# A change to a kernel

A Trainium2 kernel in Tile. Each change is traced through the code before it is run; then its result is given, and at the end why.

## The inputs

From the reference program:

~~~python
D_MODEL = 1024
BATCH = 1
SEQ = 512
DEPTH = 1
MEM_LEN = 256
ML_HEADS = 4
ML_DQK = 64
ML_DV = 128
ML_CONV = 4
ML_CHUNK = 64
ML_W = ML_HEADS * ML_DV
ML_QK_W = 2 * ML_HEADS * ML_DQK
RW_HEADS = 8
RW_DH = 64
RW_W = RW_HEADS * RW_DH
RW_DECAY_LORA = 64
RW_AAA_LORA = 64
RW_GATE_LORA = 128
RW_IN_W = 3 * RW_W + RW_DECAY_LORA + RW_AAA_LORA + RW_GATE_LORA
RW_SIZES = (RW_W, RW_W, RW_W, RW_DECAY_LORA, RW_AAA_LORA, RW_GATE_LORA)
RW_GN_EPS = 64e-5
CA_HEADS = 4
CA_DH = 128
CA_W = CA_HEADS * CA_DH
N_BRANCH = 3
IN_SIZES = (ML_QK_W, ML_W, ML_W, ML_HEADS, ML_HEADS, RW_IN_W, CA_W, N_BRANCH * D_MODEL)
D_IN = sum(IN_SIZES)
N_EXPERTS = 32
TOP_K = 4
D_FF = 1024
SWIGLU_LIMIT = 7.0
SWIGLU_ALPHA = 1.702
MOE_BLOCK = 128
DN_ALPHA = (2 * DEPTH) ** 0.25
DN_BETA = (8 * DEPTH) ** -0.25
LN_EPS = 1e-5
kernel_name = 'hybrid_mlstm_rwkv7_xattn_moe_deepnorm'
~~~

The reference program's inputs, by name, type and shape:

~~~text
x: float32 [1, 512, 1024]
mem: float32 [1, 256, 1024]
ln_in_g: float32 [1024]
ln_in_b: float32 [1024]
mem_ln_g: float32 [1024]
mem_ln_b: float32 [1024]
w_in: float32 [1, 1024, 6920]
ml_conv_w: float32 [1, 4, 512]
ml_conv_b: float32 [1, 512]
ml_ig_b: float32 [1, 4]
ml_fg_b: float32 [1, 4]
ml_norm_g: float32 [1, 512]
rw_mu: float32 [1, 1792]
rw_w0: float32 [1, 512]
rw_w_up: float32 [1, 64, 512]
rw_a0: float32 [1, 512]
rw_a_up: float32 [1, 64, 512]
rw_g_up: float32 [1, 128, 512]
rw_kk: float32 [1, 512]
rw_ka: float32 [1, 512]
rw_rk: float32 [1, 8, 64]
rw_ln_g: float32 [1, 512]
rw_ln_b: float32 [1, 512]
ca_w_kv: float32 [1, 1024, 1024]
gate_b: float32 [1, 3072]
w_br_ml: float32 [1, 512, 1024]
w_br_rw: float32 [1, 512, 1024]
w_br_ca: float32 [1, 512, 1024]
w_o: float32 [1, 1024, 1024]
ln1_g: float32 [1, 1024]
ln1_b: float32 [1, 1024]
router_w: float32 [1, 1024, 32]
router_b: float32 [1, 32]
w_gu: float32 [1, 32, 1024, 2048]
b_gu: float32 [1, 32, 2048]
w_dn: float32 [1, 32, 1024, 1024]
b_dn: float32 [1, 32, 1024]
ln2_g: float32 [1, 1024]
ln2_b: float32 [1, 1024]
~~~

## The kernel

This version passes the check below. Parts that the changes do not touch are left out, as marked.

~~~python
from contextlib import ExitStack
import numpy as np
import concourse.bass as bass
import concourse.bacc as bacc
import concourse.tile as tile
from concourse import mybir
from concourse._compat import with_exitstack
from concourse.bass_utils import run_bass_kernel_spmd
from concourse.masks import make_identity
F32 = mybir.dt.float32
F32R = mybir.dt.float32r
I32 = mybir.dt.int32
U32 = mybir.dt.uint32
AF = mybir.ActivationFunctionType
OP = mybir.AluOpType
# ... lines 16 to 22 left out
NE = 32
DFF = 1024
P = 128
# ... lines 26 to 46 left out
def kernel_fn(ctx, tc, A, out, dbg=None, upto=99):
    nc = tc.nc
    V, G, SC, PE = nc.vector, nc.gpsimd, nc.scalar, nc.tensor
# ... lines 50 to 52 left out
    wr = ctx.enter_context(tc.tile_pool(name="wr", bufs=1, side="right"))
    wrs = ctx.enter_context(ExitStack())
    sp = wrs.enter_context(tc.tile_pool(name="sp", bufs=1, side="right"))
    psum = ctx.enter_context(tc.tile_pool(name="psum", bufs=1, space=PSUM))
# ... lines 57 to 65 left out
    def split(H, L, src):
        act(H, src, AF.Copy)
        V.tensor_tensor(L, src, H.bitcast(F32), op=OP.subtract)
# ... lines 69 to 80 left out
    def params(eng, names):
        for n, c in PARAMS:
            if n in names:
                o = POFF[n] - (0 if n in first else 32)
                eng.dma_start(pin[n not in first][o:o + c, :], flat(A[n]).rearrange("(r c) -> r c", c=P))
# ... lines 86 to 91 left out
    G.memset(ones, 1.0)
    mhalf = const.tile([P, 16], F32, name="mhalf")
    G.memset(mhalf, -0.5)
    ident = const.tile([P, P], F32, name="ident")
    make_identity(nc, ident)
    def rsq(o, var, eps, n):
        G.tensor_scalar(o, var, eps, None, op0=OP.add)
        G.tensor_tensor(o, o, mhalf[:, 0:n], op=OP.pow)
# ... lines 100 to 108 left out
    def ln_hat(dst, src, s):
        V.tensor_scalar(dst, src, s[0], s[1], op0=OP.subtract, op1=OP.mult)
# ... lines 111 to 114 left out
    G.iota(idx_pm, pattern=[[1, P]], base=0, channel_multiplier=-1, allow_small_or_imprecise_dtypes=True)
    pcol = const.tile([P, 1], F32, name="pcol")
    G.iota(pcol, pattern=[[0, 1]], base=0, channel_multiplier=1, allow_small_or_imprecise_dtypes=True)
    frow = const.tile([P, P], F32, name="frow")
    G.iota(frow, pattern=[[1, P]], base=0, channel_multiplier=0, allow_small_or_imprecise_dtypes=True)
    def pv(name, i=0, n=1):
        return par[:, POFF[name] + i:POFF[name] + i + n]
    class Order:
# ... lines 123 to 125 left out
        def spawn(self, *gens):
            for g in gens:
                self.live.append([g, self.now])
# ... lines 129 to 182 left out
    def bcast(t, ap, eng=nc.gpsimd):
        n = ap.shape[-1]
        eng.dma_start(t, bass.AP(tensor=ap.tensor, offset=ap.offset, ap=[[0, P], [1, n]]))
# ... lines 186 to 198 left out
    def unit(name, src, c0, x, evac, n=S, ready=yes, K=D):
        kt = K // P
        w = 1024 // kt
        def load():
            raw = wr.tile([P, kt, w], F32, name="wraw", tag="wraw", bufs=WB)
            nc.sync.dma_start(raw, src[:, c0:c0 + w].rearrange("(k p) c -> p k c", p=P))
            return raw
        def prep():
            raw = early.pop(name, None)
            raw = load() if raw is None else raw
            H = wr.tile([P, kt, w], F32R, name="wH", tag="wH", bufs=2)
            L = wr.tile([P, kt, w], F32R, name="wL", tag="wL", bufs=2)
            split(H, L, raw)
            return H, L
        def go(u):
            H, L = u["w"]
            xx = x()
            for q in range(0, w, P):
                ps = mmps()
                for k in range(kt):
                    m3(ps[:, 0:n], (H[:, k, q:q + P], L[:, k, q:q + P]),
# ... lines 220 to 227 left out
        S_.units.append(dict(name=name, prep=prep, run=go, ready=ready, load=load))
# ... lines 229 to 231 left out
    WB, RB, LH, LL = 3, (10, 10, 1), 3, 2
# ... lines 233 to 245 left out
    def ln_T(tiles, dst, g, b, k):
# ... lines 247 to 253 left out
        V.tensor_tensor(dst[1][:, k, :], f[:, 0:n], dst[0][:, k, :].bitcast(F32), op=OP.subtract)
# ... lines 255 to 257 left out
    before = const.tile([P, P], F32, name="before")
# ... lines 259 to 271 left out
        V.tensor_scalar(before, idx_pm, 0.0, None, op0=OP.is_gt)
        V.tensor_scalar(cum, idx_pm, 0.0, None, op0=OP.is_ge)
        pmod = const.tile([P, 1], F32, name="pmod")
        V.tensor_scalar(pmod, pcol, 64.0, -64.0, op0=OP.is_ge, op1=OP.mult)
        V.tensor_tensor(pmod, pmod, pcol, op=OP.add)
# ... lines 277 to 280 left out
        V.tensor_scalar(pdiv, pcol, 64.0, None, op0=OP.is_ge)
# ... lines 282 to 284 left out
    def ln_x():
        yield LX[0]
        s = []
        for i, t in enumerate(xin):
            mu, rs = ln_stats(t, ld)
            nm = ld.tile([P, 1], F32, name="nm", tag="nm", bufs=4)
            G.tensor_scalar(nm, mu, rs, -1.0, op0=OP.mult, op1=OP.mult)
            s.append((t, rs, nm))
# ... lines 293 to 308 left out
        for i in (2, 0, 3, 1):
            e = V if i < 2 else G
# ... lines 311 to 376 left out
    G.memset(fgb, 0.0)
# ... lines 378 to 380 left out
    G.memset(ZT, 0.0)
# ... lines 382 to 391 left out
    for i in range(2):
        G.memset(shs[i][:, 0:1], 0.0)
        G.memset(ws[i][:, :, 0:1], 0.0)
# ... lines 395 to 408 left out
    G.memset(oneh, 0.0)
    G.memset(oneh[:, :, 0:1], 1.0)
# ... lines 411 to 460 left out
        V.tensor_tensor(kn, kn, a, op=OP.mult)
# ... lines 462 to 465 left out
        V.tensor_tensor(k, k, a, op=OP.mult)
# ... lines 467 to 495 left out
    def ev_conv(j):
        def ev(ps, _):
            xp = sp.tile([P, S + 3], F32, name="xp", tag="xp")
            G.memset(xp[:, 0:3], 0.0)
# ... lines 500 to 545 left out
    def ml_gates(gr):
# ... lines 547 to 558 left out
        V.tensor_scalar(den, y, 2.0, None, op0=OP.add)
        V.reciprocal(den, den)
        V.tensor_tensor(z, y, den, op=OP.mult)
        V.tensor_tensor(z2, z, z, op=OP.mult)
# ... lines 563 to 567 left out
        V.tensor_tensor(sr, sr, z, op=OP.mult)
        V.scalar_tensor_tensor(lf, f, 0.0, sr, op0=OP.min, op1=OP.subtract)
# ... lines 570 to 577 left out
        V.tensor_tensor(at_, ig, Bt, op=OP.subtract)
# ... lines 579 to 594 left out
    S_.units.append(dict(name="ifg", prep=gate_prep, run=gate_run, ready=yes))
# ... lines 596 to 614 left out
    def branch(b, w, q):
        def ev(ps, jj):
            j = 2 * q + jj
            g = gts.pop((b, j), None)
# ... lines 619 to 647 left out
    def inverse():
# ... lines 649 to 662 left out
        for j in range(31):
# ... lines 664 to 667 left out
            V.tensor_tensor(X[:, j + 1:32, 0:m], X[:, j + 1:32, 0:m], o, op=OP.subtract)
# ... lines 669 to 705 left out
    def ca_scores(hd, ps):
        for i in range(4):
# ... lines 708 to 717 left out
            ps.append(p)
# ... lines 719 to 827 left out
    def normed(i, ops):
# ... lines 829 to 840 left out
        V.tensor_tensor(on, on, mv[:, :, 0:1].to_broadcast([P, 8, 64]), op=OP.subtract)
        V.tensor_tensor(on, on, rs.unsqueeze(2).to_broadcast([P, 8, 64]), op=OP.mult)
# ... lines 843 to 849 left out
    def states():
        St = None
        for c in range(8):
# ... lines 853 to 856 left out
            SM, UV, QKt, RT, MT = ch.pop(c)
# ... lines 858 to 916 left out
    lg, posm, msum = (rt.tile([P, 4, NE], F32, name=n) for n in ("lg", "posm", "msum"))
    mask = [rt.tile([P, NE], F32, name=f"mask{i}") for i in range(2)]
# ... lines 919 to 924 left out
    info = rt.tile([P, 4, NE, 4], F32R, name="info")
    G.memset(info.bitcast(F32), 0.0)
    for i in range(4):
        V.tensor_scalar(info[:, i, :, 0], ones[:, 0:NE], pcol, i * P + 0.0, op0=OP.add, op1=OP.add)
    rwt = rt.tile([P, 8, NE], F32, name="rwt")
    c0 = rt.tile([P, NE], F32, name="c0")
    c1 = rt.tile([P, NE], F32, name="c1")
    x1_d = dram.tile([S + 1, D], F32, name="x1_d")
    acc_d = dram.tile([S + 1 + P, D], F32, name="acc_d")
    def load(b, src):
        h, ts = htile(), []
        for j in range(4):
            ts.append(spt())
# ... lines 938 to 951 left out
    def ml_weights(hd, W):
# ... lines 953 to 955 left out
        for i in range(4):
# ... lines 957 to 960 left out
            V.tensor_scalar(e[:, t0:], mb[:, t0:], at_[:, i, hd:hd + 1], 0.0, op0=OP.subtract, op1=OP.max)
# ... lines 962 to 964 left out
            G.affine_select(W[:, w0:w0 + P], W[:, w0:w0 + P], pattern=[[1, P]], compare_op=OP.is_ge,
                            fill=0.0, base=0, channel_multiplier=-1)
            yield 0.7
    def ml_out(hd, W, hn):
# ... lines 969 to 971 left out
        of = mq.tile([P, 4, P], F32, name="of", tag="of", bufs=1)
# ... lines 973 to 989 left out
        for t in range(4):
            V.tensor_scalar(hn[:, t, :], of[:, t, :], mv[:, t, 0:1], c[:, 3, t:t + 1], op0=OP.subtract, op1=OP.mult)
# ... lines 992 to 1000 left out
    def ml():
# ... lines 1002 to 1010 left out
        for n in range(6):
# ... lines 1012 to 1014 left out
            if 0 <= n - 1 < 4:
                hns[n - 1] = mq.tile([P, 4, P], F32, name="hn", tag="hn", bufs=2)
                yield from ml_out(n - 1, Ws.pop(n - 1), hns[n - 1])
            if n - 2 >= 0:
# ... lines 1019 to 1021 left out
                yield from ml_end(n - 2, hns.pop(n - 2), h)
        hs[0] = h
        flags["h0"] = 1
    def router():
# ... lines 1026 to 1029 left out
        G.memset(z, 0.0)
# ... lines 1031 to 1036 left out
        wb = sp.tile([P, 8, NE], F32, name="wb")
        for o, n in ((wb, "ln1_b"), (rwt, "ln1_g")):
            V.tensor_tensor(o, rwt, pv(n, 0, 8).unsqueeze(2).to_broadcast([P, 8, NE]), op=OP.mult)
        yield 4.0
        tp = tps()
        for o, w in ((tp[:, 0:NE], wb), (tp[:, 64:64 + NE], rwt)):
            for k in range(8):
                mm(o, ones, w[:, k, :], start=k == 0, stop=k == 7)
        V.tensor_tensor(c0, c0, tp[:, 0:NE], op=OP.add)
        V.tensor_scalar(c1, tp[:, 64:64 + NE], -1.0, None, op0=OP.mult)
# ... lines 1047 to 1055 left out
    def wo_unit(n, q):
        def prep():
            raw = wr.tile([P, 8, P], F32, name="wraw", tag="wraw", bufs=WB)
            c = n * 512 + q * P
            nc.sync.dma_start(raw, A["w_o"][0][:, c:c + P].rearrange("(k p) c -> p k c", p=P))
            split(wo[n][0][:, :, q * P:(q + 1) * P], wo[n][1][:, :, q * P:(q + 1) * P], raw)
        S_.units.append(dict(name=f"wo{n}{q}", prep=prep, run=lambda u: iter(()), ready=yes))
# ... lines 1063 to 1092 left out
    def ring(n, side="right"):
        p = ctx.enter_context(tc.tile_pool(name=f"ring{n}", bufs=1, side=side))
        return [p.tile([P, D], F32, name=f"raw{n}{i}") for i in range(RB[n])]
    def source(it, j):
        if it[0] == "G":
# ... lines 1098 to 1102 left out
    def fetch():
        src = source(*todo.pop(0))
        n = src.shape[0] // P
        raw = slots.pop(0)
        slots.append(raw)
        raw = raw.rearrange("p (k c) -> p k c", k=n)
        nc.sync.dma_start(raw, src.rearrange("(k p) c -> p k c", p=P))
        raws.append(raw)
# ... lines 1111 to 1114 left out
    def expert_plan():
        jobs = [dict(wgu=A["w_gu"][0, e], wdn=A["w_dn"][0, e]) for e in range(NE)]
        plan = []
        for e in range(NE + 1):
            job, last = jobs[e] if e < NE else None, jobs[e - 1] if e else None
            g = [("G", job, n, b) for n in range(4) for b in range(2)] if job else []
            if e == 0:
                plan += g[0:1] + [("E",)] + g[1:5] + [("F",)] + g[5:7]
            else:
                plan += g[0:2] + [("T", last)] + g[2:3]
                plan += [("D", last, q) for q in range(4)] + ([("Y",)] if e == NE - 1 else []) + g[3:7]
            plan += [("S", e + 2)] + ([("R",)] if e == 1 else []) + ([("X", jobs[e + 1])] if e + 1 < NE else []) + g[7:] + [("I", e + 2)]
# ... lines 1127 to 1149 left out
    def add_half(i, n):
        h = xrs[i][:, n * 512:(n + 1) * 512]
        V.scalar_tensor_tensor(h, h, ALPHA, wps.pop((i, n)), op0=OP.mult, op1=OP.add)
# ... lines 1153 to 1165 left out
    def logits(i, ks=range(8)):
# ... lines 1167 to 1169 left out
        for k in ks:
            PE.matmul(ps[:, 0:NE], hT[i % 2][:, k, :], rwt[:, k, :], start=k == 0, stop=k == 7)
    def choose(i):
        l = lg[:, i, :]
        V.scalar_tensor_tensor(l, c1, mvs[i][:, 0:1], wps.pop(("l", i))[:, 0:NE], op0=OP.mult, op1=OP.add)
        V.scalar_tensor_tensor(l, l, rss[i], c0, op0=OP.mult, op1=OP.add)
# ... lines 1176 to 1178 left out
        V.tensor_tensor(gt4[:, i, :], v8[:, i, 0:4], v8[:, i, 0:1].to_broadcast([P, 4]), op=OP.subtract)
        act(gt4[:, i, :], gt4[:, i, :], AF.Exp, accum_out=gs[:, i:i + 1])
        oh = ohs[i] = late.tile([P, 4, NE], F32, name="oh", tag="oh", bufs=4)
        V.tensor_tensor(oh, frow[:, 0:NE].unsqueeze(1).to_broadcast([P, 4, NE]),
                        ixf[:, i, :].unsqueeze(2).to_broadcast([P, 4, NE]), op=OP.is_equal)
        V.tensor_reduce(mask[i % 2], oh.rearrange("p j e -> p e j"), axis=AX.X, op=OP.add)
    def places(i):
        o = cps[:, i * NE:(i + 1) * NE]
        PE.matmul(o, before, mask[i % 2], start=True, stop=i == 0)
        if i:
            PE.matmul(o, ones, msum[:, i - 1, :], start=False, stop=True)
            V.tensor_tensor(msum[:, i, :], msum[:, i - 1, :], mask[i % 2], op=OP.add)
        else:
            V.tensor_copy(msum[:, 0, :], mask[0])
        V.scalar_tensor_tensor(posm[:, i, :], o, 1.0, mask[i % 2], op0=OP.add, op1=OP.mult)
        V.tensor_scalar(posm[:, i, :], posm[:, i, :], -1.0, None, op0=OP.add)
    def gates(i, eng=G):
        oh = ohs.pop(i)
        V.reciprocal(gs[:, i:i + 1], gs[:, i:i + 1])
        eng.tensor_scalar(gt4[:, i, :], gt4[:, i, :], gs[:, i:i + 1], 1.0 / ALPHA, op0=OP.mult, op1=OP.mult)
        eng.tensor_tensor(oh, oh, gt4[:, i, :].unsqueeze(2).to_broadcast([P, 4, NE]), op=OP.mult)
        eng.tensor_tensor(oh[:, 0:2, :], oh[:, 0:2, :], oh[:, 2:4, :], op=OP.add)
        eng.tensor_tensor(gm[:, i, :], oh[:, 0, :], oh[:, 1, :], op=OP.add)
        eng.tensor_copy(info[:, i, :, 1], gm[:, i, :])
        eng.tensor_tensor(info[:, i, :, 2], gm[:, i, :], info[:, i, :, 1].bitcast(F32), op=OP.subtract)
    def x1_rows(i):
        x = xrs[i]
        if i < 3:
            ln_hat(x, x, (mvs[i][:, 0:1], rss[i]))
            G.tensor_tensor(x, x, g1, op=OP.mult)
            G.tensor_tensor(x, x, b1, op=OP.add)
        else:
            V.scalar_tensor_tensor(x, x, mvs[i][:, 0:1], g1, op0=OP.subtract, op1=OP.mult)
            V.scalar_tensor_tensor(x, x, rss[i], b1, op0=OP.mult, op1=OP.add)
    def keep_x1(i):
        nc.sync.dma_start(x1_d[1 + i * P:1 + (i + 1) * P, :], xrs[i])
        if i < 2:
            keep_acc(i)
    def keep_acc(i):
        (nc.sync if i < 2 else nc.gpsimd).dma_start(acc_d[1 + i * P:1 + (i + 1) * P, :], xrs[i])
    turns = {}
    def turn(name, tiles):
        turns[name] = turns.get(name, -1) + 1
        return tiles[turns[name] % len(tiles)]
    def pick(eng, Sx, i, pos, base=0):
        if base:
            eng.tensor_scalar(Sx[:, i, :], frow, float(base), pos, op0=OP.add, op1=OP.is_equal)
        else:
            eng.tensor_scalar(Sx[:, i, :], frow, pos, None, op0=OP.is_equal)
    def rows_of(tb):
        f = ep.tile([P, 1], F32, name="tf", tag="tf", bufs=4)
        ii = ep.tile([P, 2], I32, name="ti", tag="ti", bufs=4)
        V.tensor_scalar(f, tb, 0.5, None, op0=OP.is_lt)
        V.scalar_tensor_tensor(ii[:, 0:1], f, BIG, tb, op0=OP.mult, op1=OP.add)
        V.scalar_tensor_tensor(ii[:, 1:2], f, dumrow, tb, op0=OP.mult, op1=OP.add)
        return ii
    def gate_of(tb):
        g = ep.tile([P, 2], F32, name="tg", tag="tg", bufs=4)
        V.tensor_copy(g[:, 0:1], tb[:, 0:1])
        V.tensor_tensor(g[:, 1:2], g[:, 0:1], tb[:, 1:2], op=OP.add)
        return g[:, 1:2]
    def tables(eng, Sx, pos, inf, base):
        for i in range(4):
            pick(eng, Sx, i, pos(i), base)
        yield
        tb = tps("tb")
        for i in range(4):
            PE.matmul(tb[:, 0:4], Sx[:, i, :], inf(i), start=i == 0, stop=i == 3)
        yield rows_of(tb[:, 0:1]), gate_of(tb[:, 1:3])
    def gather(gi):
        G.indirect_dma_start(xg, None, x1_d[:, :], bass.IndirectOffsetOnAxis(ap=gi, axis=0),
                             bounds_check=S, oob_is_err=False)
    def halves(o, tp, bs=range(2)):
        for b in bs:
            split(*(t[:, 4 * b:4 * b + 4, :].rearrange("p k t -> p (k t)") for t in o), tp[b])
    def transposed(t, o):
        for b in range(2):
            tp = tps()
            for k in range(4):
                PE.transpose(tp[:, k * P:(k + 1) * P], t[:, (4 * b + k) * P:(4 * b + k + 1) * P], ident)
            halves(o, {b: tp}, [b])
        return o
    def high():
        raw = raws.pop(0)
# ... lines 1263 to 1271 stand in the diff
        PE.matmul(ps, sel[r:r + 64, :], bHL[r:r + 64, c:c + 512], start=True, stop=False)
    def up(job, n, b, j, w):
        if b == 0 and j == 0:
            job["ps"] = mmps("gu")
            biased(job["ps"], job["sel"], n)
            if n == 0:
                job["h"] = h_
        ps, x = job["ps"], job["x"]
        for k in range(2):
            kk = 4 * b + 2 * j + k
            mm3(ps, (x[0][:, kk, :], x[1][:, kk, :]), (w[0][:, k, :], w[1][:, k, :]), False, kk == 7)
        if kk < 7:
            return None
        pv2 = ps.rearrange("p (c two) -> p c two", two=2)
        gl, ln = turn("gl", gls)
        V.tensor_scalar(gl, pv2[:, :, 0], 7.0, None, op0=OP.min)
        V.tensor_scalar(ln, pv2[:, :, 1], 7.0, -7.0, op0=OP.min, op1=OP.max)
        job["left"] = [lambda: act(gl, gl, AF.Gelu_apprx_sigmoid),
                       lambda: V.scalar_tensor_tensor(job["h"][:, n * 256:(n + 1) * 256], ln, 1.0, gl, op0=OP.add, op1=OP.mult)]
        return job["left"]
    def down(job, q, j, w):
        if q == 0 and j == 0:
            job["pd"] = [mmps("dn") if job.get("past") else psum.tile([P, 512], F32, name="dn", tag="o", bufs=2)
                         for _ in range(2)]
            for n in range(2):
                biased(job["pd"][n], job["sel"], 4 + n)
        hT = job["hT"]
        kk = 2 * q + j
        for n in range(2):
            mm3(job["pd"][n], (hT[0][:, kk, :], hT[1][:, kk, :]),
                (w[0][:, 0, n * 512:(n + 1) * 512], w[1][:, 0, n * 512:(n + 1) * 512]), False, kk == 7)
        if kk < 7:
            return
        if "SxT" in job:
            return
        y = y_
        for n in range(2):
            act(y[:, n * 512:(n + 1) * 512], job["pd"][n], AF.Copy, scale=job["gate"])
        G.indirect_dma_start(acc_d[:, :], bass.IndirectOffsetOnAxis(ap=job["si"], axis=0), y, None,
                             bounds_check=S + P, oob_is_err=True, compute_op=OP.add)
    def turned_back(SxT, Sx):
        tp = tps()
        for i in range(4):
            PE.transpose(tp[:, i * P:(i + 1) * P], Sx[:, i, :].bitcast(F32), ident)
        act(SxT.rearrange("p i t -> p (i t)"), tp, AF.Copy)
    def gated_rows(job, yy):
        job["yy"] = yy
        for n in range(2):
            c = slice(n * 512, (n + 1) * 512)
            act(yy[0][:, c], job["pd"][n], AF.Copy, scale=job["gate"])
            V.scalar_tensor_tensor(yy[1][:, c], job["pd"][n], job["gate"], yy[0][:, c].bitcast(F32),
                                   op0=OP.mult, op1=OP.subtract)
    def combined(ps, job, i, n, start):
# ... lines 1325 to 1338 stand in the diff
        def follow():
            for f in list(later):
                if f:
                    f.pop(0)()
                if not f:
                    later.remove(f)
        end = [it for it in plan if it[0] == "G"][-1]
        for it in plan:
            if it[0] in "GD":
                n = ENDH if it is end else LH
                for j in range(2):
                    ahead(n)
                    follow()
                    ahead(n)
                    w = lows.pop(0)
                    f = up(*it[1:], j, w) if it[0] == "G" else down(*it[1:], j, w)
                    if f:
                        later.append(f)
            elif it[0] == "T":
                while it[1]["left"]:
                    it[1]["left"].pop(0)()
                it[1]["hT"] = transposed(it[1]["h"], ops[2])
            elif it[0] == "X":
                it[1]["x"] = transposed(xg, ops[1] if "past" in it[1] else turn("x", ops[0:2]))
            else:
                do[it[0]](*it[1:])
    steps = {}
    def select(eng, e):
        jobs[e]["sel"] = turn("sel", sels)
        eng.tensor_scalar(jobs[e]["sel"], ones, id32[:, e:e + 1], None, op0=OP.mult)
    def first(e, eng=G):
        if e < NE:
            jobs[e]["Sx"] = turn("Sx", Sxs)
            steps[e] = tables(eng, jobs[e]["Sx"], lambda i: posm[:, i, e:e + 1], lambda i: info[:, i, e, :], 0)
            next(steps[e])
            select(eng, e)
    def second(e):
        if e < NE:
            ii, jobs[e]["gate"] = next(steps.pop(e))
            jobs[e]["si"] = ii[:, 1:2]
            gather(ii[:, 0:1])
    big = rt.tile([P, 2], F32, name="big")
    trips = rt.tile([P, 1], I32, name="trips")
    pos_d = dram.tile([P, 4, NE], F32, name="pos_d")
    inf_d = dram.tile([P, 4, NE, 4], F32, name="inf_d")
    id_d = dram.tile([P, NE], F32, name="id_d")
    def rounds():
        tot = tps("tot")
        PE.matmul(tot[:, 0:NE], ones, msum[:, 3, :], start=True, stop=True)
        V.tensor_reduce(big[:, 0:1], tot[:, 0:NE], axis=AX.X, op=OP.max)
        V.tensor_scalar(big[:, 1:2], big[:, 0:1], float(CAP), None, op0=OP.is_gt)
        V.tensor_copy(trips, big[:, 1:2])
    id32 = late.tile([P, NE], F32, name="id32")
    for r in range(0, P, 32):
        V.tensor_copy(id32[r:r + 32, :], ident[r:r + 32, r:r + 32])
    dumrow = late.tile([P, 1], F32, name="dumrow")
    V.tensor_scalar(dumrow, pcol, float(S + 1), None, op0=OP.add)
    Sx0 = late.tile([P, 4, P], F32R, name="Sx0")
    xas = []
    def early(i, bs=range(2)):
        for b in bs:
            if i == 0:
                xas.append(mmps("xa") if b else psum.tile([P, 512], F32, name="xa", tag="o", bufs=2))
            for k in range(4):
                PE.matmul(xas[b][:, k * P:(k + 1) * P], xrs[i][:, (4 * b + k) * P:(4 * b + k + 1) * P],
                          Sx0[:, i, :].bitcast(F32), start=i == 0 and k == 0, stop=i == 3 and k == 3)
    for i in range(4):
        wo_half(i, 0)
        add_half(i, 0)
        r, c = 64 * (i // 2), slice(i % 2 * 768, i % 2 * 768 + 768)
        split(bHL[r:r + 32, c], bHL[r + 32:r + 64, c], braw[r:r + 32, c])
    bts.close()
    wos[0].close()
    fill(ring(1))
    wo_half(0, 1)
    add_half(0, 1)
    stats(0)
    wo_half(1, 1)
    turned(0, 0)
    turned(0, 1)
# ... lines 1419 to 1435 left out
    turned(2, 0)
    turned(2, 1)
    choose(1)
    x1_rows(2)
    keep_x1(1)
    wo_half(3, 1, range(3, 6))
    places(1)
    pick(V, Sx0, 1, posm[:, 1, 0:1])
    logits(2)
    turned(3, 0)
    choose(2)
    keep_x1(2)
    wo_half(3, 1, range(6, 8))
    add_half(3, 1)
    stats(3)
    turned(3, 1)
    places(2)
    pick(V, Sx0, 2, posm[:, 2, 0:1])
    early(0)
    logits(3, range(4))
    early(1)
    wos[1].close()
    ring2 = ring(2, "left")
    ep = ctx.enter_context(tc.tile_pool(name="ep", bufs=1))
    xhH = xnp.tile([P, 32, P], F32R, name="xhH", tag="xnH")
    xhL = xnp.tile([P, 32, P], F32R, name="xhL", tag="xnL")
    ops = [(xhH[:, 8 * i:8 * i + 8, :], xhL[:, 8 * i:8 * i + 8, :]) for i in range(3)]
    Sxs = [xhH[:, 24 + 4 * i:28 + 4 * i, :] for i in range(2)]
    sels = [xhL[:, 24 + i, :] for i in range(4)]
    xg = yx[:, 0, :]
    gls = [(yx[:, 2, 512 * i:512 * i + 256], yx[:, 2, 512 * i + 256:512 * i + 512]) for i in range(2)]
    h_, y_ = yx[:, 3, :], yx[:, 1, :]
    highs.append(high())
    x1_rows(3)
    logits(3, range(4, 8))
    early(2)
    choose(3)
    fill(ring2)
    fill(xrs[0:2])
    places(3)
    pick(V, Sx0, 3, posm[:, 3, 0:1])
    early(3)
    select(V, 0)
    jobs[0]["x"] = turn("x", ops[0:2])
    halves(jobs[0]["x"], xas)
    keep_x1(3)
    fill(xrs[2:4])
    ahead()
    first(1)
    for i in range(4):
        gates(i)
    def early_rows():
        tb = tps("tb")
        for i in range(4):
            PE.matmul(tb[:, 0:2], jobs[1]["Sx"][:, i, :], info[:, i, 1, 0:4:3], start=i == 0, stop=i == 3)
        ii = rows_of(tb[:, 0:1])
        gather(ii[:, 0:1])
        jobs[1]["si"] = ii[:, 1:2]
    def late_gates():
        jobs[0]["Sx"] = Sx0
        for e in range(2):
            tb = tps("tb")
            for i in range(4):
                PE.matmul(tb[:, 0:4], jobs[e]["Sx"][:, i, :], info[:, i, e, :], start=i == 0, stop=i == 3)
            jobs[e]["gate"] = gate_of(tb[:, 1:3])
            if e == 0:
                jobs[e]["si"] = rows_of(tb[:, 0:1])[:, 1:2]
    fins, order = [], (2, 3, 0, 1)
    def ending():
        fins.extend(slots.pop(0) for _ in range(8))
        for i in order:
            if i > 1:
                nc.sync.dma_start(fins[i + 2], x1_d[1 + i * P:1 + (i + 1) * P, :])
            nc.sync.dma_start(fins[i], acc_d[1 + i * P:1 + (i + 1) * P, :])
            if i in order[1::2]:
                n = order.index(i) // 2
                bcast(fins[6 + n], A[("ln2_g", "ln2_b")[n]][0], nc.sync)
        jobs[-1]["SxT"] = xhL[:, 28:32, :]
        turned_back(jobs[-1]["SxT"], jobs[-1]["Sx"])
    work(plan, dict(S=first, I=second, R=rounds, E=early_rows, F=late_gates, Y=ending))
# ... lines 1516 to 1522 stand in the diff
            PE.matmul(ln[i][n], ident, fin[i][:, n * 512:(n + 1) * 512], start=True, stop=False)
    def summed(i):
        ps = ln[i]
        st = ep.tile([P, 2, 6], F32, name="st", tag="st", bufs=2)
        for n in range(2):
            combined(ps[n], jobs[-1], i, n, False)
            V.bn_stats(st[:, n, :], ps[n])
        mv = ep.tile([P, 2], F32, name="mv", tag="mv", bufs=4)
        V.bn_aggr(mv, st.rearrange("p a b -> p (a b)"))
        rs = ep.tile([P, 2], F32, name="rs", tag="rs", bufs=4)
        rsq(rs[:, 0:1], mv[:, 1:2], LN_EPS / ALPHA ** 2, 1)
        if order.index(i) not in byV:
            G.tensor_scalar(rs[:, 1:2], mv[:, 0:1], rs[:, 0:1], -1.0, op0=OP.mult, op1=OP.mult)
        ln[i] = last[i]
        ln["rs", i] = rs
        for n in range(2):
            c = slice(n * 512, (n + 1) * 512)
            if order.index(i) in byV:
                V.scalar_tensor_tensor(ln[i][:, c], ps[n], mv[:, 0:1], fins[6][:, c], op0=OP.subtract, op1=OP.mult)
            else:
                act(ln[i][:, c], ps[n], AF.Identity, bias=rs[:, 1:2], scale=rs[:, 0:1])
    def ended(i):
        p = order.index(i)
        for n in range(2):
            c = slice(n * 512, (n + 1) * 512)
# ... lines 1548 to 1558 stand in the diff
        added(order[0])
        between()
        for p in range(5):
            if p < 4:
                summed(order[p])
            if p < 3:
                added(order[p + 1])
            if p:
                ended(order[p - 1])
    last_norm(lambda: gated_rows(jobs[-1], [o.rearrange("p k t -> p (k t)") for o in ops[0]]))
    starts.close()
    with tc.For_i(0, nc.values_load(trips[0:1, 0:1], min_val=0, max_val=1), 1):
        nc.gpsimd.dma_start(pos_d[:, :, :], posm)
        nc.gpsimd.dma_start(inf_d[:, :, :, :], info.bitcast(F32))
        nc.gpsimd.dma_start(id_d[:, :], id32)
        with tc.For_i(0, NE, 1) as e:
            pe = ep.tile([P, 4], F32, name="pe", tag="pe")
            nc.sync.dma_start(pe, pos_d[:, :, DS(e, 1)].rearrange("p i e -> p (i e)"))
            ie = ep.tile([P, 4, 4], F32R, name="ie", tag="ie")
            ief = ep.tile([P, 4, 4], F32, name="ief", tag="ief")
            nc.sync.dma_start(ief, inf_d[:, :, DS(e, 1), :].rearrange("p i e c -> p (i e) c"))
            V.tensor_copy(ie, ief)
            ide = ep.tile([P, 1], F32, name="ide", tag="ide")
            nc.sync.dma_start(ide, id_d[:, DS(e, 1)])
            sel = turn("sel", sels)
            V.tensor_scalar(sel, ones, ide, None, op0=OP.mult)
            for base in range(CAP, S, CAP):
                t = tables(V, Sxs[0], lambda i: pe[:, i:i + 1], lambda i: ie[:, i, :], base)
                next(t)
                ii, gg = next(t)
                gather(ii[:, 0:1])
                job = dict(wgu=A["w_gu"][0, DS(e, 1)].rearrange("e k c -> (e k) c"),
                           wdn=A["w_dn"][0, DS(e, 1)].rearrange("e k c -> (e k) c"),
                           sel=sel, gate=gg, SxT=Sxs[1], past=True)
                p = ([("X", job)] + [("G", job, n, b) for n in range(4) for b in range(2)] + [("T", job)] +
                     [("D", job, q) for q in range(4)])
                todo.extend((it, j) for it in p if it[0] in "GD" for j in range(2))
                work(p, {})
                turned_back(job["SxT"], Sxs[0])
                gated_rows(job, [ep.tile([P, D], F32R, name="eL", tag="eL", bufs=LL + 1) for _ in range(2)])
                for i in range(4):
                    for n in range(2):
                        ps, o = tps(), fin[i][:, n * 512:(n + 1) * 512]
                        combined(ps, job, i, n, True)
                        V.tensor_tensor(o, o, ps, op=OP.add)
        with tc.manual_schedule():
            last_norm()
_INS = ["x", "mem", "ln_in_g", "ln_in_b", "mem_ln_g", "mem_ln_b", "w_in", "ml_conv_w", "ml_conv_b", "ml_ig_b",
        "ml_fg_b", "ml_norm_g", "rw_mu", "rw_w0", "rw_w_up", "rw_a0", "rw_a_up", "rw_g_up", "rw_kk", "rw_ka",
        "rw_rk", "rw_ln_g", "rw_ln_b", "ca_w_kv", "gate_b", "w_br_ml", "w_br_rw", "w_br_ca", "w_o", "ln1_g",
        "ln1_b", "router_w", "router_b", "w_gu", "b_gu", "w_dn", "b_dn", "ln2_g", "ln2_b"]
def kernel(**inputs):
    nc = bacc.Bacc("TRN2", target_bir_lowering=False, num_devices=1)
    arrays = {}
    aps = {}
    for n in _INS:
        a = np.ascontiguousarray(np.asarray(inputs[n]))
        arrays[f"in_{n}_dram"] = a
        aps[n] = nc.dram_tensor(f"in_{n}_dram", a.shape, mybir.dt.from_np(a.dtype), kind="ExternalInput").ap()
    out = nc.dram_tensor("out_0_dram", (1, S, D), F32, kind="ExternalOutput").ap()
    with tile.TileContext(nc) as tc:
        kernel_fn(tc, aps, out)
    r = run_bass_kernel_spmd(nc, [arrays], core_ids=[0])
    return r.results[0]["out_0_dram"]
~~~

## The check

Each version is built for the chip and then run in the instruction-level simulator with its race detector on. The run must end, and the outputs must be finite and agree with the reference within bounds. A version can fail by a data race, a semaphore race, a deadlock, NaN or inf, wrong values, a read of memory that it has not written, or a refusal by the build. The simulator fills memory that was never written with NaN and refuses most reads of bytes that still belong to an earlier tile. Tile gives a tile its slot at its first write; tiles of one tag take their slots in the order in which the code first writes them, while other ready work may be reordered; a deadlock over slots is found when the kernel is built.

## Change 1, to the kernel above

~~~diff
--- before.py
+++ after.py
@@ -1263,9 +1263,9 @@
         H = ep.tile(list(raw.shape), F32R, name="eH", tag="eH", bufs=LH + 1)
         act(H, raw, AF.Copy)
         return raw, H
-    def rest(raw, H, eng=V):
+    def rest(raw, H):
         L = ep.tile(list(H.shape), F32R, name="eL", tag="eL", bufs=LL + 1)
-        eng.tensor_tensor(L, raw, H.bitcast(F32), op=OP.subtract)
+        V.tensor_tensor(L, raw, H.bitcast(F32), op=OP.subtract)
         return H, L
     def biased(ps, sel, n):
         r, c = 64 * (n // 3), n % 3 * 512
@@ -1325,14 +1325,12 @@
         for t in range(2):
             PE.matmul(ps, job["SxT"][:, i, :], job["yy"][t][:, n * 512:(n + 1) * 512], start=start and t == 0, stop=t == 1)
     ENDH = 1
-    highs, lows, later, made = [], [], [], [0]
-    helped = {NE * 24 - n for n in (8, 6)}
+    highs, lows, later = [], [], []
     def ahead(n=LH):
         while raws and len(highs) + len(lows) <= n:
             highs.append(high())
         while highs and len(lows) <= LL:
-            lows.append(rest(*highs.pop(0), G if made[0] in helped else V))
-            made[0] += 1
+            lows.append(rest(*highs.pop(0)))
         while todo and len(raws) + len(highs) < len(slots):
             fetch()
     def work(plan, do):
@@ -1516,7 +1514,7 @@
     for i in (2, 3):
         G.tensor_tensor(fins[i], fins[i], fins[i + 2], op=OP.add)
     fin, last = fins[0:4], [slots.pop(0) for _ in range(4)]
-    ln, byV, byG = {}, (0, 3), ((1, 0), (1, 1), (2, 0))
+    ln, byV, byG = {}, (0,), ((1, 0), (1, 1), (2, 0))
     def added(i):
         ln[i] = [(mmps if order.index(i) % 2 else tps)("fs") for _ in range(2)]
         for n in range(2):
@@ -1548,11 +1546,11 @@
             o = ln[i][:, c]
             if p in byV:
                 V.scalar_tensor_tensor(o, o, ln["rs", i][:, 0:1], fins[7][:, c], op0=OP.mult, op1=OP.add)
-                if p == 3:
-                    nc.sync.dma_start(out[0, i * P:(i + 1) * P, c], o)
             else:
                 V.tensor_tensor(o, o, fins[6][:, c], op=OP.mult)
                 (G if (p, n) in byG else V).tensor_tensor(o, o, fins[7][:, c], op=OP.add)
+            if p == 3:
+                nc.sync.dma_start(out[0, i * P:(i + 1) * P, c], o)
         if p < 3:
             nc.sync.dma_start(out[0, i * P:(i + 1) * P, :], ln[i])
     def last_norm(between=lambda: None):
~~~

### Trace

**Step 1. The hunks.**
- Hunk 1: `rest` loses `eng`, so the low-half subtract always runs on `V`. It touches tag `eL` (`bufs=LL + 1` = 3), `eH` (4 slots) and the `raw` ring slots.
- Hunk 2: `made` and `helped` go, and `ahead` calls `rest(*highs.pop(0))`.
- Hunk 3: `byV` goes from `(0, 3)` to `(0,)`. It touches `summed` and `ended` at position 3, `rs[:, 1:2]`, the `fs` PSUM tiles, `last[i]`, `fins[6]` and `fins[7]`.
- Hunk 4: the per-half store for `p == 3` moves out of the `byV` branch. It touches `out` and `ln[i]`.

**Step 2. Which calls change in hunks 1 and 2.**
- Each expert has 8 `G` items and 4 `D` items, each with `j` in 0..1, so 24 `rest` calls. The main plan has 32 × 24 = 768.
- `helped` = {760, 762}. Only calls 760 and 762 ran on `G`; calls 0, 1, the middle call 384 and the last call 767 were on `V` already.
- Calls 760 to 767 are the last expert's eight down chunks.
- The overflow loop traces calls from 768 on, which were never in `helped`.
- Is `made`, `helped` or a third argument to `rest` still used? The printed code shows none. `ahead` is the only printed caller of `rest`, and the new signature matches it.

**Step 3. Legality and readiness of the subtract on `V`.**
- `V.tensor_tensor(L, raw, H.bitcast(F32), op=OP.subtract)` has three SBUF operands. `raw` is a full `[P, k, c]` view, and `H` and `L` take its shape.
- Both inputs start at partition 0. The Trainium skill, "VectorE: DVE Perf Modes", ties its two-input hang to SBUF inputs starting in different quadrants, which does not apply here.
- `H` is written by `act(H, raw, AF.Copy)` in `high()`, and `raw` by the DMA in `fetch`. Both precede the read in code order, on Tile tiles, so Tile makes the wait for `V` as it did for `G`.
- The next write to those ring slots is a DMA, or the write to `last[i]` after `slots.pop(0)`. It waits on whichever engine read the tile.

**Step 4. Can the `eL` slots deadlock?**
- The first write of L760 needs the slot of L757, freed once the `mm3` matmuls of its chunk have read it.
- Those matmuls need L757, `hT` and `pd`, all written earlier in code order. `ahead` stops at `len(lows) <= LL`, so at most 3 lows are outstanding, matching `bufs=3`.
- Tiles of tag `eL` are first written in code order, 757, 758 and on to 767. No consumer of L757 depends on a `V` instruction that needs L760.
- Neighbours on `V` are L759, L761 and the `gl`/`ln`/`h` work of the last up-projection, all ahead of `T` in code.
- No wait leaves with the removed `G` work. The adds `G.tensor_tensor(fins[i], fins[i], fins[i + 2])` depend on the `ending` loads through their own tiles. The chain has no cycle.

**Step 5. Which tile takes the new path.**
- `order = (2, 3, 0, 1)`, so position 3 is `i = 1`.
- `last_norm` runs: added(2), between, summed(2), added(3), summed(3), added(0), ended(2), summed(0), added(1), ended(3), summed(1), ended(0), ended(1).
- `added(1)` takes two tiles from `mmps("fs")`, since `order.index(1) % 2` = 1. This is unchanged.

**Step 6. Is `rs[:, 1:2]` written before the new read?**
- The new reader is `act(ln[i][:, c], ps[n], AF.Identity, bias=rs[:, 1:2], scale=rs[:, 0:1])`.
- The writer is guarded by `if order.index(i) not in byV:`, which is now true for position 3. `G.tensor_scalar(rs[:, 1:2], mv[:, 0:1], rs[:, 0:1], -1.0, ...)` therefore writes −mean·rstd first, under the same name.
- Its inputs are `mv`, written by `V.bn_aggr`, and `rs[:, 0:1]`, written by `rsq` on `G`. All are SBUF, so GpSimd touches no PSUM.
- Tags `mv` and `rs` have 4 slots for 4 tiles per `last_norm`. No allocation is added, and no unwritten column is read.

**Step 7. Values on the new path.**
- Old: ((ps − mean)·g)·rstd + b.
- New: ACT gives ps·rstd − mean·rstd. `ended` then runs `V.tensor_tensor(o, o, fins[6][:, c], op=OP.mult)` and the add of `fins[7][:, c]`.
- (3, 0) and (3, 1) are not in `byG`, so the add runs on `V`.
- `fins[6]` and `fins[7]` are loaded in `ending`: `order[1::2]` = (3, 1) gives n = 0 (`ln2_g`) and n = 1 (`ln2_b`).
- The algebra is the same. The difference is fp32 rounding, and for normalised rows with a small mean·rstd that is a few ulp.

**Step 8. PSUM bank conflict between ACT and DVE?**
- The Trainium skill, "PSUM — Partial Sum Buffer", says two engines on one bank and quadrant collide, read against read included. ACT now reads `ps[n]`, which `V.bn_stats(st[:, n, :], ps[n])` also reads.
- The ACT read needs `rs`, `rs` needs `mv`, and `mv` needs both `bn_stats` through `V.bn_aggr(mv, st...)`. Those in turn follow the `combined` matmuls. Both DVE reads and all PE writes are complete first.
- After the change, no `V` instruction reads these two tiles later.
- Each `[P, 512]` fp32 tile fills its own bank. The slot's release now includes the ACT read.
- The body of `mmps` and its `bufs` are left out. The order and count of its allocations are unchanged.

**Step 9. Output coverage.**
- p = 0, 1, 2 (i = 2, 3, 0) store whole rows through `if p < 3`: rows 256–383, 384–511 and 0–127.
- p = 3 (i = 1) now reaches `if p == 3:` at loop level, after the add. n = 0 stores rows 128–255, columns 0–511; n = 1 stores columns 512–1023.
- Without hunk 4 these rows would have gone unstored; with it every element is written once per `last_norm`.
- Each store reads `o` after its last write in code order, a tracked tile dependency.

**Step 10. The second `last_norm`, under `tc.manual_schedule()`.**
- The code of this context is left out.
- Walking the code order for position 3: on ACT, the two new activations follow those of summed(0). They need `G`'s `rs` write, which needs `V.bn_aggr` of summed(1).
- On `V`, `bn_aggr` precedes ended(0) and ended(1), and only ended(1) needs the new activations.
- On `G`, the new `tensor_scalar` comes before the add for (2, 0) in ended(0) and does not depend on it.
- Every dependency points backward in code order, so this order has no cycle. The stores cover the same `out` regions as before.

**Step 11. Weighing.**
- Hunks 1 and 2 move two subtracts to an engine for which the operands are legal, with slot order intact.
- Hunks 3 and 4 switch one tile to the ACT path and carry its store along.
- The riskiest new access is the ACT read of `ps[n]` with `bias=rs[:, 1:2]` for `i = 1`. It is closed by `if order.index(i) not in byV:`, which writes the bias, and by the chain through `V.bn_aggr`, which puts it after the DVE reads of the bank.
- The remaining uncertainty lies in the omitted `mmps` and `manual_schedule` code. The version is expected to pass.

Verdict before the run: it passes the check (chance of passing: 93 in 100).

### Result

The version passed the check.

## Why change 1 passed

A near version produced NaN or inf:

~~~text
output 0 (1, 512, 1024): relative error nan (under 2e-2 is asked for); farthest at (0, 128, 0): nan for 6.078305244445801; 131072 of 524288 elements are not finite
~~~

From that version to this one:

~~~diff
--- before.py
+++ after.py
@@ -1547,9 +1547,9 @@
             if p in byV:
                 V.scalar_tensor_tensor(o, o, ln["rs", i][:, 0:1], fins[7][:, c], op0=OP.mult, op1=OP.add)
-                if p == 3:
-                    nc.sync.dma_start(out[0, i * P:(i + 1) * P, c], o)
             else:
                 V.tensor_tensor(o, o, fins[6][:, c], op=OP.mult)
                 (G if (p, n) in byG else V).tensor_tensor(o, o, fins[7][:, c], op=OP.add)
+            if p == 3:
+                nc.sync.dma_start(out[0, i * P:(i + 1) * P, c], o)
         if p < 3:
             nc.sync.dma_start(out[0, i * P:(i + 1) * P, :], ln[i])
~~~

The weakest place was the store of the last tile. With `order = (2, 3, 0, 1)`, position 3 is `i = 1`, rows 128 to 255 of `out`. The whole-row store under `if p < 3:` skips it. In the kernel before the change, the store under `if p == 3:` sat inside `if p in byV:` and ran because `byV` held 3. With `byV` = `(0,)`, that branch runs for p = 0 alone, where `p == 3` is false. The change lifts `if p == 3:` to loop level, so both 512-column halves leave after the `fins[7]` add.

The near version kept the store nested. Its message fits: the element it names as farthest is (0, 128, 0), the first row of `i = 1`, and 131072 = 128 × 1024 elements are not finite, one tile exactly. Nothing wrote those rows, so they held the simulator's NaN fill. On a chip they would likely keep old DRAM contents (not run).

The rule comes from the code: each element of `out` needs a store that is reached on the branch its tile takes. The new bias read is covered by `if order.index(i) not in byV:`, which writes `rs[:, 1:2]`; both versions share that line.

The trace in hindsight. Step 9 decided it: it listed the rows of each store and saw that rows 128 to 255 go unstored without the moved `if p == 3:`, which the near run confirms. Step 4 is false in two details. Chunk 757 belongs to the last expert's up-projection, since 758 and 759 are `g[7:]` and 760 to 767 are the down chunks, so its matmuls in `up` need `job["x"]` and `job["ps"]`, not `hT` and `pd`. L761 is written after `T` in code, not ahead of it, because `ENDH = 1` keeps `ahead` from taking a new high during the last `G` item. The step's conclusion, no deadlock over `eL`, held in the run. Step 11 ranked the ACT read with `bias=rs[:, 1:2]` as riskiest, while the near version broke at the store. Step 7's "a few ulp" was an estimate; the run shows agreement within bounds and no more. Step 8 rested on the left-out `mmps`, step 10 on the left-out `manual_schedule`. The pass shows that both build. Whether the overflow loop with the second `last_norm` took its trip depends on `trips` and is not shown.

To carry over. When a change alters the set that selects a branch, such as `byV`, list every store nested in that branch and count the output rows that each reachable store covers.
